# A change to a kernel

A Trainium2 kernel in Tile. Each change is traced through the code before it is run; then its result is given, and at the end why.

## The inputs

From the reference program:

~~~python
D_MODEL = 1024
BATCH = 1
SEQ = 1024
DEPTH = 1
D_MIX = 2 * D_MODEL
CONV_W = D_MIX // 4
CONV_K = 31
RET_W = D_MIX // 4
RET_HEADS = 4
RET_HD = RET_W // RET_HEADS
RET_CHUNK = 128
MLA_W = D_MIX // 2
MLA_HEADS = 8
MLA_V_HD = MLA_W // MLA_HEADS
MLA_NOPE = 128
MLA_ROPE = 64
MLA_Q_RANK = 384
MLA_KV_RANK = 256
ATTN_BLOCK = 128
ROPE_BASE = 10000.0
EPS = 1e-6
OFF_RET = 2 * CONV_W
OFF_QLAT = OFF_RET + 3 * RET_W
OFF_KVLAT = OFF_QLAT + MLA_Q_RANK
OFF_KROPE = OFF_KVLAT + MLA_KV_RANK
OFF_GATE = OFF_KROPE + MLA_ROPE
N_IN = OFF_GATE + D_MIX
SPLIT_POINTS = (OFF_RET, OFF_QLAT, OFF_KVLAT, OFF_KROPE, OFF_GATE)
kernel_name = "hybrid_conv_retention_mla_encoder"
_drawn_inputs = setup_inputs
def setup_inputs(seed: int = 0) -> dict:
    key = jax.random.key(seed)
    ks = jax.random.split(key, 16)
    f32 = jnp.float32
    nrm = lambda k, shape, s: jax.random.normal(k, shape, f32) * s
    base_logit = jnp.log(2.0 ** (5.0 + jnp.arange(RET_HEADS, dtype=f32)) - 1.0)
    return {
        "x": nrm(ks[0], (BATCH, SEQ, D_MODEL), 1.0),
        "norm_g": 1.0 + nrm(ks[1], (DEPTH, D_MODEL), 0.02),
        "w_in": nrm(ks[2], (DEPTH, D_MODEL, N_IN), D_MODEL ** -0.5),
        "conv_dw_w": nrm(ks[3], (DEPTH, CONV_K, CONV_W), CONV_K ** -0.5),
        "conv_dw_b": nrm(ks[4], (DEPTH, CONV_W), 0.02),
        "conv_ln_g": 1.0 + nrm(ks[5], (DEPTH, CONV_W), 0.02),
        "conv_ln_b": nrm(ks[6], (DEPTH, CONV_W), 0.02),
        "ret_decay_logit": base_logit[None, None, :] + nrm(ks[7], (DEPTH, 2, RET_HEADS), 0.1),
        "mla_qa_g": 1.0 + nrm(ks[8], (DEPTH, MLA_Q_RANK), 0.02),
        "mla_w_uq": nrm(ks[9], (DEPTH, MLA_Q_RANK, MLA_HEADS * (MLA_NOPE + MLA_ROPE)), MLA_Q_RANK ** -0.5),
        "mla_kva_g": 1.0 + nrm(ks[10], (DEPTH, MLA_KV_RANK), 0.02),
        "mla_w_ukv": nrm(ks[11], (DEPTH, MLA_KV_RANK, MLA_HEADS * (MLA_NOPE + MLA_V_HD)), MLA_KV_RANK ** -0.5),
        "w_out": nrm(ks[12], (DEPTH, D_MIX, D_MODEL), D_MIX ** -0.5),
        "final_g": 1.0 + nrm(ks[13], (D_MODEL,), 0.02),
    }
def setup_inputs(seed=0):
    import zlib
    import numpy as np
    out = dict(_drawn_inputs(seed))
    spreads = {}
    factors = {'norm_g': 4.117,
     'conv_dw_b': 8.0,
     'conv_ln_g': 8.0,
     'conv_ln_b': 8.0,
     'mla_qa_g': 8.0,
     'mla_kva_g': 8.0,
     'final_g': 2.739}
    for name, (base, spread) in spreads.items():
        noise = np.random.default_rng([zlib.crc32(name.encode()), seed]).standard_normal(out[name].shape)
        drawn = base * np.exp(spread * noise) if base else spread * noise
        out[name] = __import__('jax').numpy.asarray(drawn.astype(out[name].dtype))
    for name, factor in factors.items():
        out[name] = (out[name] * factor).astype(out[name].dtype)
    return out
~~~

## The kernel

This version passes the check below. Parts that the changes do not touch are left out, as marked.

~~~python
from contextlib import ExitStack
import numpy as np
import concourse.bass as bass
import concourse.tile as tile
from concourse import bass_isa, mybir
F32 = mybir.dt.float32
F32R = mybir.dt.float32r
AF = mybir.ActivationFunctionType
ALU = mybir.AluOpType
AX = mybir.AxisListType
ADD, SUB, MUL, MAX = ALU.add, ALU.subtract, ALU.mult, ALU.max
P = 128
S = 1024
D = 1024
KT = D // P
HS = 512
CONV_K = 31
HALO = CONV_K // 2
NC_CONV = 4
RH = 4
C = 128
NCH = S // C
MH = 8
QT = 3
KVT = 2
NG = 16
EPS = 1e-6
KSCALE = 128.0 ** -0.5
SM_SCALE = 192.0 ** -0.5
UW = 256
NU = 21
VH_BUFS = 10
K_BUFS, Q_BUFS = 4, 2
P_BUFS, PT_BUFS = 2, 3
NWA = 5
NYA = 5
LTB = 3
PRO = ["up", "pp", "pp", "pv", "S", "S", "up", "pp"]
MAIN2 = ["pp", "pp"]
BG2 = ["qk", "up", "qk", "up", "qk", "pv"]
T18, T19 = 8, 8
XN = [4, 1, 1, 1, 1, 1, 1, 1]
LASTC = [(0, 0, 256), (1, 0, HS), (0, 256, HS)]
SQD = (7,)
W2_BUFS = 11
NWARM = 12
POOL_SPLIT = range(4, 18)
V_G, V_CW, V_CB, V_LG, V_LB, V_QG, V_KG = 0, 8, 132, 136, 140, 144, 147
NV = 149
def body(tc, xT, x, w_in, w_uqn, w_uqr, w_uk, w_uv, w_out, vecs, decay, final_g,
         t_ret, t_mla, t_idx, t_iota, idm, out):
    nc = tc.nc
    act, dve, pool, pe, sp = nc.scalar, nc.vector, nc.gpsimd, nc.tensor, nc.sync
    def stt(eng, o, a, s, b, op0, op1):
        eng.scalar_tensor_tensor(o, a, s, b, op0=op0, op1=op1)
    def tt(eng, o, a, b, op):
        eng.tensor_tensor(o, a, b, op=op)
    def split_l(eng, lo, src, hi, scale=1.0):
        stt(eng, lo, src, scale, hi.bitcast(F32), MUL, SUB)
    root = ExitStack()
    const = root.enter_context(tc.tile_pool(name="const", bufs=1, side="left"))
    psx = ExitStack()
    psp = [psx.enter_context(tc.tile_pool(name="psum", bufs=1, space=bass.MemoryType.PSUM))]
    PSB = {"qk": 3, "pp": 2, "pv": 1, "up": 2}
    cnt = [0]
    def ps(tag, w=HS):
        cnt[0] += 1
        return psp[0].tile([P, w], F32, name=f"ps{cnt[0]}", tag=tag, bufs=PSB[tag])
    MAIN = ["qk", "pp", "qk", "pp", "qk"]
    BG = ["up", "up", "pv"]
    rr = {"m": 0, "b": 0}
    def ps_main():
        rr["m"] += 1
        return ps(MAIN[rr["m"] % len(MAIN)])
    def ps_bg():
        rr["b"] += 1
        return ps(BG[rr["b"] % len(BG)])
    def mk(pl, shape, dt=F32, tag=None, bufs=None):
        cnt[0] += 1
        kw = {} if bufs is None else {"bufs": bufs}
        return pl.tile(shape, dt, name=f"{tag}{cnt[0]}", tag=tag, **kw)
    r_dram = tc.dram_tile([S], F32, name="r_dram")
    g_dram = [tc.dram_tile([P, S], F32, name=f"g_dram{i}") for i in range(NG)]
    y_dram = [tc.dram_tile([P, S], F32, name=f"y_dram{i}") for i in range(NG)]
    l_dram = [tc.dram_tile([P, S], F32, name=f"l_dram{i}") for i in range(QT + KVT + 1)]
    vec = mk(const, [P, NV], tag="vec")
    rcol = mk(const, [P, KT], tag="rcol")
    eps_c = mk(const, [P, 8], tag="epsc")
    pool.memset(eps_c, -0.5)
    cwh = mk(const, [P, NC_CONV * CONV_K], tag="cwh")
    ones = mk(const, [P, P], tag="ones")
    pool.memset(ones, 1.0)
    def rsqrt_col(o, a, scale, eps):
        pool.tensor_scalar(o, a, scale, eps, op0=MUL, op1=ADD)
        n = o.shape[-1]
        pool.tensor_tensor(o, o, eps_c[:, :n], op=ALU.pow)
    p1x = ExitStack()
    p1 = p1x.enter_context(tc.tile_pool(name="p1", bufs=1, side="left"))
    xH = [mk(p1, [P, S], F32R, tag=f"xH{k}") for k in range(KT)]
    xL = [mk(p1, [P, S], F32R, tag=f"xL{k}") for k in range(KT)]
    rbc = mk(p1, [P, S], tag="rbc")
    r0x = ExitStack()
    r0 = r0x.enter_context(tc.tile_pool(name="r0", bufs=1, side="right"))
    cvx = ExitStack()
    cv = cvx.enter_context(tc.tile_pool(name="cv", bufs=1, side="right"))
    ssx = mk(cv, [P, S], tag="cm")
    def load_x(k, n):
        tf = mk(cv, [P, S + 2 * HALO], tag="hp", bufs=4)[:, :S]
        g = vec[:, V_G + k:V_G + k + 1]
        for i in range(n):
            c = slice(i * S // n, (i + 1) * S // n)
            sp.dma_start(tf[:, c], xT[k * P:(k + 1) * P, c])
            if k == 0 and i == 0:
                pool.dma_start(vec, vecs)
                w0[0][2](0, 1)
            act.activation(xH[k][:, c], tf[:, c], AF.Identity, scale=g)
            split_l(dve, xL[k][:, c], tf[:, c], xH[k][:, c], g)
        xraw.append(tf)
    def sq_x(k):
        tf = xraw[k]
        if k == 0:
            act.activation(ssx, tf, AF.Square)
        else:
            act.activation(tf, tf, AF.Square)
            tt(dve if k in SQD else pool, ssx, ssx, tf, ADD)
    xraw = []
    def load_w(u, g, steps=()):
        hi = mk(p1, [P, 4, UW], F32R, tag="wh", bufs=4)
        lo = mk(p1, [P, 4, UW], F32R, tag="wl", bufs=4)
        t = mk(p1, [P, 4, UW], tag="wraw", bufs=2)
        def piece(a, b):
            sp.dma_start(t[:, a:b], w_in[u, g, :, a:b])
            act.copy(hi[:, a:b], t[:, a:b])
            split_l(dve, lo[:, a:b], t[:, a:b], hi[:, a:b])
        if steps is None:
            return hi, lo, piece
        sp.dma_start(t, w_in[u, g])
        act.copy(hi, t)
        if u in POOL_SPLIT:
            tt(pool, lo, t, hi.bitcast(F32), SUB)
        else:
            split_l(dve, lo, t, hi)
        return hi, lo
    def load_unit(u):
        pr = [load_w(u, 0), load_w(u, 1)]
        return [(pr[k // 4][0][:, k % 4, :], pr[k // 4][1][:, k % 4, :]) for k in range(KT)]
    def mm3(o, sh, sl, mh, ml, first, last, skip=False):
        pe.matmul(o, sh, mh, start=first, stop=False, skip_group_check=skip)
        pe.matmul(o, sh, ml, start=False, stop=False, skip_group_check=skip)
        pe.matmul(o, sl, mh, start=False, stop=last, skip_group_check=skip)
    a_half = {}
    def ev_conv(ci, hp):
        def ev(t, h, o):
            hs = slice(h * HS, (h + 1) * HS)
            if t == 0:
                a = mk(cv, [P, HS], tag="ca", bufs=4)
                dve.tensor_tensor(a, o, rbc[:, hs], op=MUL)
                a_half[ci, h] = a
            else:
                b = mk(cv, [P, HS], tag="cb", bufs=2)
                dve.tensor_tensor(b, o, rbc[:, hs], op=MUL)
                act.activation(b, b, AF.Tanh, scale=0.5)
                stt(dve, hp[:, HALO + h * HS:HALO + (h + 1) * HS], b, 1.0, a_half[ci, h], ADD, MUL)
        return ev
    def ev_gate(gi):
        def ev(t, h, o):
            hs = slice(h * HS, (h + 1) * HS)
            a = mk(p1, [P, HS], tag="ga", bufs=2)
            dve.tensor_tensor(a, o, rbc[:, hs], op=MUL)
            act.activation(a, a, AF.Silu)
            sp.dma_start(g_dram[gi + t][:, hs], a)
        return ev
    gpool = [p1, "ga", 2]
    def ev_gate_t(gi):
        def ev(t, h, o):
            hs = slice(h * HS, (h + 1) * HS)
            a = mk(gpool[0], [P, HS], tag=gpool[1], bufs=gpool[2])
            gpool[:] = gpool[3:] + gpool[:3]
            stt(dve, a, o, 0.5, rbc[:, hs], MUL, MUL)
            act.activation(o, a, AF.Tanh)
            stt(dve, a, o, 1.0, a, ADD, MUL)
            sp.dma_start(g_dram[gi + t][:, hs], a)
        return ev
    bg = []
    def tick(n):
        while n > 0 and bg:
            g = bg.pop(0)
            try:
                next(g)
                n -= 1
                if g in rrobin:
                    bg.append(g)
                else:
                    bg.insert(0, g)
            except StopIteration:
                pass
    rrobin = []
    def drain():
        tick(1 << 30)
    def run_unit(u, w, ev, nxt, per, hook=None):
        res = None
        for t in range(2):
            for h in range(2):
                o = ps(first8.pop(0)) if first8 else ps_main()
                for k in range(KT):
                    if rrobin:
                        tick((k + 1) * per // KT - k * per // KT)
                    wh, wl = w[k]
                    mm3(o, wh[:, t * P:(t + 1) * P], wl[:, t * P:(t + 1) * P],
                        xH[k][:, h * HS:(h + 1) * HS], xL[k][:, h * HS:(h + 1) * HS],
                        k == 0, k == KT - 1)
                if t == 0 and h == 0 and nxt < NU:
                    res = load_unit(nxt)
                ev(t, h, o)
                if not rrobin:
                    tick(per)
                if hook is not None and t == 0 and h == 0:
                    hook()
        return res
# ... lines 220 to 224 left out
    for i in range(NWARM):
        pe.matmul(oz[:, :P], wz, wz, start=True, stop=True)
    w0 = []
    for k in range(KT):
        if k % 4 == 0:
            w0.append(load_w(0, k // 4, None))
        if k == 1:
            w0[0][2](1, 2)
        elif k > 0 and k % 2 == 0:
            w0[k // 4][2](k % 4, k % 4 + 2)
        load_x(k, XN[k])
        wh, wl = w0[k // 4][0][:, k % 4, :], w0[k // 4][1][:, k % 4, :]
        n = S // 4 if XN[k] == 4 else HS
        for h in range(2):
            for c in range(0, HS, n):
                for t in range(2):
                    c0 = h * HS + c
                    mm3(o4[2 * t + h][:, c:c + n], wh[:, t * P:(t + 1) * P], wl[:, t * P:(t + 1) * P],
                        xH[k][:, c0:c0 + n], xL[k][:, c0:c0 + n], k == 0 and c == 0, k == KT - 1, True)
        if k > 0:
            sq_x(k - 1)
    sq_x(KT - 1)
    dve.tensor_scalar(cwh, vec[:, V_CW:V_CB], 0.5, None, op0=MUL)
    wn = load_unit(1)
    hps, accs = [], []
    for i in range(NC_CONV):
        hp = mk(cv, [P, S + 2 * HALO], tag="hp", bufs=4)
        pool.memset(hp[:, :HALO], 0.0)
        pool.memset(hp[:, HALO + S:], 0.0)
        hps.append(hp)
        accs.append(mk(cv, [P, S], tag="acc", bufs=4))
    def row_rsqrt(ss, scale, eps, o, d):
        col = mk(const, [P, KT], tag="rrc", bufs=2)
        c = ps_bg()
        for n in range(KT):
            pe.matmul(c[:, n:n + 1], ss.rearrange("p (q n) -> p n q", n=KT)[:, n, :], ones[:, 0:1], start=True, stop=True)
        dve.tensor_scalar(col, c[:, :KT], scale, eps, op0=MUL, op1=ADD)
        pool.tensor_tensor(col, col, eps_c[:, :KT], op=ALU.pow)
        sp.dma_start(d.rearrange("(p n) -> p n", n=KT), col)
        if o is not None:
            sp.dma_start(o, d.rearrange("(o s) -> o s", o=1).to_broadcast([P, S]))
    row_rsqrt(ssx, 1.0 / D, EPS, rbc, r_dram)
    sp.dma_start(rcol, r_dram.rearrange("(t p) -> p t", p=P))
    dec = mk(const, [P, 8], tag="dec")
    sp.dma_start(dec, decay.to_broadcast([P, 8]))
    lg = mk(const, [P, 8], tag="lg")
    e1 = mk(const, [P, 8], tag="e1")
    e2 = mk(const, [P, 8], tag="e2")
    e3 = mk(const, [P, 8], tag="e3")
    act.activation(e1, dec, AF.Abs)
    act.activation(e1, e1, AF.Exp, scale=-1.0)
    dve.tensor_scalar(e2, e1, 2.0, None, op0=ADD)
    dve.reciprocal(e2, e2)
    dve.tensor_tensor(e1, e1, e2, op=MUL)
    dve.tensor_tensor(e2, e1, e1, op=MUL)
    NT = 9
    dve.memset(e3, 1.0 / (2 * NT + 1))
    for i in range(NT - 1, -1, -1):
        dve.tensor_tensor(e3, e3, e2, op=MUL)
        dve.tensor_scalar(e3, e3, 1.0 / (2 * i + 1), None, op0=ADD)
    dve.tensor_tensor(e3, e3, e1, op=MUL)
    dve.tensor_scalar(dec, dec, 0.0, None, op0=ALU.min)
    stt(dve, lg, e3, -2.0, dec, MUL, ADD)
    cr_dram = tc.dram_tile([S], F32, name="cr_dram")
    cm = mk(cv, [P, S], tag="cm")
    va = mk(cv, [P, S], tag="va")
    def conv_gen(ci):
        hp, acc = hps[ci], accs[ci]
        wv = cwh[:, ci * CONV_K:(ci + 1) * CONV_K]
        dve.tensor_scalar(acc, hp[:, 0:S], wv[:, 0:1], vec[:, V_CB + ci:V_CB + ci + 1], op0=MUL, op1=ADD)
        yield
        for j in range(1, CONV_K):
            stt(dve, acc, hp[:, j:j + S], wv[:, j:j + 1], acc, MUL, ADD)
            yield
        if ci > 0:
            tt(dve, cm, accs[0] if ci == 1 else cm, acc, ADD)
            yield
# ... lines 302 to 337 left out
        wn = run_unit(u, wn, ev_conv(u, hps[u]), u + 1, 3)
# ... lines 339 to 341 left out
        wn = run_unit(u, wn, ev_gate(2 * (u - 4)), u + 1, 4)
    i2 = mk(const, [P, P], tag="i2")
    sp.dma_start(i2, idm[1])
    lss = mk(cv, [P, S], tag="lss")
    lsk = mk(cv, [P, S], tag="lsk")
    def ev_lat(i0):
        def ev(t, h, o):
            i = i0 + t
            hs = slice(h * HS, (h + 1) * HS)
            a = mk(cv, [P, HS], tag="ca", bufs=4)
            tt(dve, a, o, rbc[:, hs], MUL)
            sp.dma_start(l_dram[i][:, hs], a)
            if i < 5:
                dst = lss if i < QT else lsk
                if i in (0, QT):
                    act.activation(dst[:, hs], a, AF.Square)
                else:
                    sq = mk(cv, [P, HS], tag="cb", bufs=2)
                    act.activation(sq, a, AF.Square)
                    tt(pool, dst[:, hs], dst[:, hs], sq, ADD)
        return ev
    for u in range(8, 11):
        wn = run_unit(u, wn, ev_lat(2 * (u - 8)), u + 1, 4)
    lq_dram = tc.dram_tile([S], F32, name="lq_dram")
    lk_dram = tc.dram_tile([S], F32, name="lk_dram")
    for ss, n, d in ((lss, 384.0, lq_dram), (lsk, 256.0, lk_dram)):
        row_rsqrt(ss, 1.0 / n, EPS, None, d)
    def trig(pl, tag):
        c, s_ = mk(pl, [P, S], tag=tag, bufs=2), mk(pl, [P, S], tag=tag, bufs=2)
        sp.dma_start(c, t_ret[0])
        sp.dma_start(s_, t_ret[1])
        tt(pool, c, c, rbc, MUL)
        tt(pool, s_, s_, rbc, MUL)
        return c, s_
    def ev_rope(dst, tr, tmp):
        cosr, sinr = tr
        def ev(t, h, o):
            hs = slice(h * HS, (h + 1) * HS)
            a, b = tmp()
            dve.tensor_tensor(a, o, cosr[:, hs], op=MUL)
            dve.tensor_tensor(b[0:64], o[64:128], sinr[64:128, hs], op=MUL)
            dve.tensor_tensor(b[64:128], o[0:64], sinr[0:64, hs], op=MUL)
            tt(pool, dst[:, t, hs], a, b, ADD)
        return ev
    def run_v(u, w, nxt, vN, per):
        res = None
        for sp2 in range(4):
            o = ps_main()
            for j in range(2):
                st = 2 * sp2 + j
                for k in range(KT):
                    kk_ = j * KT + k
                    if rrobin:
                        tick((kk_ + 1) * per // 16 - kk_ * per // 16)
                    mm3(o[:, j * UW:(j + 1) * UW], xH[k][:, st * P:(st + 1) * P], xL[k][:, st * P:(st + 1) * P],
                        w[k][0], w[k][1], k == 0, k == KT - 1)
            if sp2 == 0 and nxt < NU:
                res = load_unit(nxt)
            for j in range(2):
                st = 2 * sp2 + j
                act.activation(vN[:, st, :], o[:, j * UW:(j + 1) * UW], AF.Identity, scale=rcol[:, st:st + 1])
            if not rrobin:
                tick(per)
        return res
    kT, qT, vN = [None, None], [None, None], [None, None]
    kT[0], qT[0] = mk(r0, [P, 2, S], tag="k0"), mk(r0, [P, 2, S], tag="q0")
    vN[0] = mk(r0, [P, NCH, UW], tag="v0")
    tr0 = trig(cv, "xn")
    tmp0 = lambda: (mk(cv, [P, HS], tag="ca", bufs=4), mk(cv, [P, HS], tag="ca", bufs=4))
    wn = run_unit(11, wn, ev_rope(kT[0], tr0, tmp0), 12, 4)
    wn = run_unit(12, wn, ev_rope(qT[0], tr0, tmp0), 13, 4)
    wn = run_v(13, wn, 14, vN[0], 4)
    wn = run_unit(14, wn, ev_gate_t(8), 15, 6)
    drain()
    cvx.close()
    rtx = ExitStack()
    rt = rtx.enter_context(tc.tile_pool(name="rt", bufs=1, reuse_waits="tile", side="right"))
    kT[1], qT[1] = mk(rt, [P, 2, S], tag="k1"), mk(rt, [P, 2, S], tag="q1")
    vN[1] = mk(rt, [P, NCH, UW], tag="v1")
    tr1 = trig(rt, "b4")
    ident = mk(const, [P, P], tag="ident")
    sp.dma_start(ident, idm[0])
    def w2():
        return mk(rt, [P, HS], tag="w2", bufs=W2_BUFS)
    big = {"n": 0, "tile": None, "t": 0}
    def w2r(h):
        if h < 2:
            return mk(rt, [P, HS], F32R, tag="w2", bufs=W2_BUFS)
        i = big["n"] % 4
        big["n"] += 1
        if i == 0:
            big["t"] = (big["t"] + 1) % 3
            big["tile"] = mk(r0, [P, 2, S], F32R, tag=("v0", "k0", "q0")[big["t"]])
        return big["tile"][:, i // 2, i % 2 * HS:(i % 2 + 1) * HS]
# ... lines 436 to 443 left out
    act.activation(gC, lg, AF.Exp, scale=float(C))
# ... lines 445 to 460 left out
        for hf in range(2):
# ... lines 462 to 495 left out
        for hf in range(2):
# ... lines 497 to 551 left out
    wn = run_unit(15, wn, ev_rope(kT[1], tr1, tmp1), 16, 5)
    wn = run_unit(16, wn, ev_rope(qT[1], tr1, tmp1), 17, 5)
    wn = run_v(17, wn, 18, vN[1], 5)
    rrobin += [ret_gen(2), ret_gen(3)]
    bg += rrobin[1:]
    wn = run_unit(18, wn, ev_gate_t(10), 19, T18)
    wn = run_unit(19, wn, ev_gate_t(12), 20, T19)
    def hook():
        drain()
        rtx.close()
        r0x.close()
        fin = root.enter_context(tc.tile_pool(name="fin", bufs=1, reuse_waits="tile", side="right"))
        la = latx.enter_context(tc.tile_pool(name="la", bufs=1, reuse_waits="tile", side="right"))
        wt = wtx.enter_context(tc.tile_pool(name="wt", bufs=1, reuse_waits="tile", side="right"))
        late.extend([fin, la, wt])
        lx = lxx.enter_context(tc.tile_pool(name="lx", bufs=1, reuse_waits="tile", side="right"))
        late.append(lx)
        gpool[:] = [wt, "xr", 1, wt, "xs", 1]
    late, latx, wtx, lxx = [], ExitStack(), ExitStack(), ExitStack()
    wn = run_unit(20, wn, ev_gate_t(14), 21, 14, hook)
    fin, la, wt, lx = late
    lH = [mk(la, [P, S], F32R, tag=f"lH{i}") for i in range(5)]
    lL = [mk(la, [P, S], F32R, tag=f"lL{i}") for i in range(5)]
    def wload(src, n, w, tag):
        r = mk(wt, [P, HS], tag="wr", bufs=2)[:, :n * w].rearrange("p (n w) -> p n w", n=n)
        hi = mk(wt, [P, n, w], F32R, tag="wh" + tag)
        lo = mk(wt, [P, n, w], F32R, tag="wl" + tag)
        sp.dma_start(r, src)
        act.copy(hi, r)
        split_l(dve, lo, r, hi)
        return hi, lo
    def lw_k(h):
        return wload(w_uk[h], KVT, P, "k")
    def lw_q(h):
        return wload(w_uqn[h], QT, P, "q")
    def lw_r(p):
        return wload(w_uqr[p], QT, P, "r")
    def lw_v(p):
        return wload(w_uv[p], KVT, 256, "v")
    W = {("k", 0): lw_k(0), ("v", 0): lw_v(0)}
    W["r", 0] = lw_r(0)
    W["q", 0] = lw_q(0)
    def half(i):
        return slice(i * HS, (i + 1) * HS)
    def row_bc(pl, tag, d, h):
        t = mk(pl, [P, HS], tag=tag)
        sp.dma_start(t, d[half(h)].rearrange("(o s) -> o s", o=1).to_broadcast([P, HS]))
        return t
    krt, rows = [], {}
    def lat_rows(h):
        rows[1, h] = row_bc(fin, "rb", lk_dram, h)
        rows[0, h] = row_bc(wt, "xh", lq_dram, h)
    def lat(i, h):
        pl, tag, n = LT.pop(0)
        LT.append((pl, tag, n))
        t = mk(pl, [P, HS], tag=tag, bufs=n)
        sp.dma_start(t, l_dram[i][:, half(h)])
        g = vec[:, V_QG + i:V_QG + i + 1]
        tt(dve, t, t, rows[int(i >= QT), h], MUL)
        act.activation(lH[i][:, half(h)], t, AF.Identity, scale=g)
        split_l(dve, lL[i][:, half(h)], t, lH[i][:, half(h)], g)
    LT = [(lx, "lt", LTB)] * LTB + [(fin, "osb", 2), (fin, "g", 2)] * 2
    lat_rows(0)
    for i in range(QT + KVT):
        lat(i, 0)
    for h in range(2):
        t, tk = mk(lx, [P, HS], tag="kr", bufs=2), mk(fin, [P, HS], tag="g" if h else "osb", bufs=2)
        sp.dma_start(t, l_dram[5][:, half(h)])
        sp.dma_start(tk, t_mla[2][:, half(h)])
        tt(pool, t, t, tk, MUL)
        krt.append(t)
    p1x.close()
    psx.close()
    psp[0] = root.enter_context(tc.tile_pool(name="psa", bufs=1, space=bass.MemoryType.PSUM, reuse_waits="tile"))
# ... lines 626 to 628 left out
    at = atx.enter_context(tc.tile_pool(name="at", bufs=1, reuse_waits="tile", side="left"))
# ... lines 630 to 632 left out
    PRO_ = list(PRO)
    def sc(tag, bufs, dt=F32):
        return mk(at, [P, HS], dt, tag=tag, bufs=bufs)
    def g_kr():
        for h in range(2):
            o = ps_up()
            pe.matmul(o, i2, krt[h], start=True, stop=True)
            act.copy(K2[0:64, half(h)], o[0:64])
            act.copy(K3[64:128, half(h)], o[64:128])
            split_l(dve, K2[64:128, half(h)], o[64:128], K3[64:128, half(h)])
            split_l(dve, K3[0:64, half(h)], o[0:64], K2[0:64, half(h)])
    def ps_up():
        tag = PRO_.pop(0) if PRO_ else "up"
        return ps(tag, 2 * HS)[:, :HS] if tag == "S" else ps(tag)
    def up3(w, lat, n, hf):
        o = ps_up()
        for k in range(n):
            mm3(o, w[0][:, k, :], w[1][:, k, :], lH[lat + k][:, half(hf)], lL[lat + k][:, half(hf)], k == 0, k == n - 1)
        return o
    def g_k(h, hf):
        o = up3(W["k", h], QT, KVT, hf)
        hi, lo = sc("kH", K_BUFS, F32R), sc("kL", K_BUFS, F32R)
        act.copy(hi, o)
        split_l(dve, lo, o, hi)
        kk[h, hf] = hi, lo
    def g_q(h, hf):
        o = up3(W["q", h], 0, QT, hf)
        hi, lo = sc("qH", Q_BUFS, F32R), sc("qL", Q_BUFS, F32R)
        act.activation(hi, o, AF.Identity, scale=SM_SCALE)
        split_l(dve, lo, o, hi, SM_SCALE)
        qq[h, hf] = hi, lo
    rst = {}
    def g_r(p, hf):
        o = up3(W["r", p], 0, QT, hf)
        xr = mk(wt, [P, HS], tag="xr")
        xs = mk(wt, [P, HS], tag="xs")
        cs = [mk(wt, [P, HS], tag=g) for g in ("cosm", "sinm")]
        for i in range(2):
            sp.dma_start(cs[i], t_mla[i][:, half(hf)])
        act.copy(xr, o)
        for q in range(4):
            s0 = (q ^ 1) * 32
            sp.dma_start(xs[q * 32:(q + 1) * 32], xr[s0:s0 + 32])
        rst[p, hf] = xr, xs, cs
    def g_r2(p, hf):
        xr, xs, cs = rst.pop((p, hf))
        tt(pool, xr, xr, cs[0], MUL)
        tt(pool, xs, xs, cs[1], MUL)
        tt(pool, xr, xr, xs, ADD)
        xh = mk(wt, [P, HS], F32R, tag="xh")
        act.copy(xh, xr)
        a, b = sc("QA", 2, F32R), sc("QB", 3, F32R)
        split_l(dve, a[0:64], xr[0:64], xh[0:64])
        split_l(dve, b[0:64], xr[64:128], xh[64:128])
        act.copy(a[64:128], xh[0:64].bitcast(F32))
        act.copy(b[64:128], xh[64:128].bitcast(F32))
        q2[2 * p, hf], q2[2 * p + 1, hf] = a, b
    def g_v(p, i):
        wh, wl = W["v", p]
        o = ps_up()
        for j in range(2):
            st = 2 * i + j
            for k in range(KVT):
                ss = slice(st * P, (st + 1) * P)
                mm3(o[:, j * 256:(j + 1) * 256], lH[QT + k][:, ss], lL[QT + k][:, ss], wh[:, k, :], wl[:, k, :],
                    k == 0, k == KVT - 1)
        for j in range(2):
            kt = 2 * i + j
            oj = o[:, j * 256:(j + 1) * 256]
            hi = mk(at, [P, 256], F32R, tag="vH", bufs=VH_BUFS)
            lo = mk(at, [P, 256], F32R, tag="vL", bufs=VH_BUFS)
            act.copy(hi, oj)
            split_l(dve, lo, oj, hi)
            vv[p, kt] = hi, lo
    class Unit:
        def __init__(self, u):
            self.h, self.qh = u // 2, u % 2
            self.rs = mk(at, [P, 4], tag="rs", bufs=2)
            self.p = []
            self.PT = [None, None]
        def qk(self, i):
            t, j = i // 2, i % 2
            if j == 0:
                self.S = ps("S", 2 * HS)
            kh, kl = kk[self.h, j]
            qh, ql = qq[self.h, self.qh]
            Q2 = q2[self.h, self.qh]
            ts = slice(t * P, (t + 1) * P)
            o = self.S[:, half(j)]
            pe.matmul(o, qh[:, ts], kh, start=True, stop=False)
            pe.matmul(o, qh[:, ts], kl, start=False, stop=False)
            pe.matmul(o, ql[:, ts], kh, start=False, stop=False)
            pe.matmul(o, Q2[:, ts], K2[:, half(j)], start=False, stop=False)
            pe.matmul(o, Q2[:, ts], K3[:, half(j)], start=False, stop=True)
            if j == 1:
                nm = mk(at, [P, 1], tag="nm", bufs=4)
                dve.tensor_reduce(nm, self.S, axis=AX.X, op=MAX, negate=True)
                p = mk(at, [P, S], tag="P", bufs=P_BUFS)
                act.activation(p, self.S, AF.Exp, bias=nm, accum_out=self.rs[:, t:t + 1])
                self.p.append(p)
        def tr(self, t, j):
            if t == 0:
                self.PT[j] = [mk(at, [P, 4, HS], F32R, tag=g, bufs=PT_BUFS) for g in ("PH", "PL")]
            ph, pl = (v[:, :, t * P:(t + 1) * P] for v in self.PT[j])
            o = ps("pp")
            for c in range(4):
                pe.transpose(o[:, c * P:(c + 1) * P], self.p[t][:, (4 * j + c) * P:(4 * j + c + 1) * P], ident)
            o = o.rearrange("p (c q) -> p c q", c=4)
            act.copy(ph, o)
            split_l(dve, pl, o, ph)
        def norm(self):
            i = self.h * 2 + self.qh
            self.g = mk(fin, [P, HS], tag="g", bufs=2)
            sp.dma_start(self.g, g_dram[8 + self.h][:, half(self.qh)])
            dve.reciprocal(self.rs, self.rs)
            d = tc.dram_tile([HS], F32, name=f"rs_dram{i}")
            sp.dma_start(d.rearrange("(t p) -> p t", p=P), self.rs)
            rb = mk(fin, [P, HS], tag="rb", bufs=1)
            sp.dma_start(rb, d.rearrange("(o s) -> o s", o=1).to_broadcast([P, HS]))
            tt(pool, self.g, self.g, rb, MUL)
        def pvs(self, q):
            if q == 0:
                self.pv = ps("pv")
            p, c = self.h // 2, (self.h % 2) * P
            ph, pl = self.PT[q // 2]
            for i in range(2 * q, 2 * q + 2):
                vh, vl = vv[p, i]
                mm3(self.pv, vh[:, c:c + P], vl[:, c:c + P], ph[:, i % 4], pl[:, i % 4], i == 0, i == 7)
        def fin(self):
            o = mk(fin, [P, HS], tag="osb", bufs=2)
            tt(dve, o, self.pv, self.g, MUL)
            sp.dma_start(y_dram[8 + self.h][:, half(self.qh)], o)
    tail = ExitStack()
    tail.enter_context(tc.manual_schedule(engines={mybir.EngineType.PE}))
    lat_rows(1)
    g_r(0, 0)
    g_k(0, 0)
    g_v(0, 0)
    g_v(0, 1)
    lat(3, 1)
    lat(4, 1)
    g_r2(0, 0)
    g_kr()
    g_q(0, 0)
    g_k(0, 1)
    for i in range(QT):
        lat(i, 1)
    lxx.close()
    def ld(kind, i, f):
        return lambda: W.update({(kind, i): f(i)})
    def slot_plan(u):
        p, r = u // 4, u % 4
        a, b = 2 * p, 2 * p + 1
        last = p == MH // 2 - 1
        if r == 0:
            d = {0: [lambda: g_q(a, 1)], 1: [lambda: g_k(b, 0)], 2: [ld("q", b, lw_q)],
                 6: [lambda: g_v(p, 1)], 7: [lambda: g_v(p, 2)]}
            if not last:
                d[3] = [ld("r", p + 1, lw_r)]
            if p == 0:
                d[0].insert(0, ld("k", b, lw_k))
                d[1].insert(0, lambda: g_r(0, 1))
                d[3] = [lambda: g_r2(0, 1)] + d[3]
                d[6] = [lambda: g_v(0, 2)]
                d[7] = [lambda: g_v(0, 3)]
            return d
        if r == 1:
            d = {0: [lambda: g_v(p, 3)], 1: [lambda: g_q(b, 0)], 6: [lambda: g_k(b, 1)]}
            if p == 0:
                del d[0]
            if not last:
                d[2] = [ld("v", p + 1, lw_v)]
                d[7] = [lambda: g_r(p + 1, 0)]
            return d
        if r == 2:
            d = {0: [lambda: g_q(b, 1)]}
            if not last:
                d[0].append(ld("k", a + 2, lw_k))
                d[1] = [lambda: g_r2(p + 1, 0)]
                d[2] = [ld("q", a + 2, lw_q)]
                d[6] = [lambda: g_k(a + 2, 0)]
                d[7] = [lambda: g_k(a + 2, 1)]
            return d
        if last:
            return {}
        return {0: [ld("k", b + 2, lw_k), lambda: g_r(p + 1, 1)], 1: [lambda: g_q(a + 2, 0)],
                3: [lambda: g_r2(p + 1, 1)], 6: [lambda: g_v(p + 1, 0)]}
    fg_y = {}
    NUN = 2 * MH
    def wo_mm(st, k, c, a=0, b=HS):
        yh, yl = fg_y[st // 4, k]
        ss = slice((st % 4) * P, (st % 4 + 1) * P)
        cs = slice(c * HS + a, c * HS + b)
        mm3(ob[st % 4][c][:, a:b], yh[:, ss], yl[:, ss], woH[k][:, cs], woL[k][:, cs], k == 0, k == NG - 1, st == 7)
    prev = None
    for u in range(NUN):
        cur = Unit(u)
        plan = slot_plan(u)
        if u == NUN - 2:
            for f in plan.pop(0):
                f()
            wtx.close()
            latx.close()
            pax = ExitStack()
            pa = pax.enter_context(tc.tile_pool(name="pa", bufs=1, reuse_waits="tile", side="right"))
            woH = [mk(pa, [P, D], F32R, tag=f"woH{k}") for k in range(NWA)]
            woL = [mk(pa, [P, D], F32R, tag=f"woL{k}") for k in range(NWA)]
            rp = [pa, 1, 1]
            def wo_load(k):
                t = mk(rp[0], [P, D], tag="wor", bufs=rp[1])
                sp.dma_start(t, w_out[k * P:(k + 1) * P, :])
                act.copy(woH[k], t)
                split_l(dve, woL[k], t, woH[k])
            def y_load(hf, k):
                if rp[0] is not pa and k % 2:
                    t = mk(fin, [P, HS], tag="g", bufs=2)
                else:
                    t = mk(rp[0], [P, HS], tag="yr", bufs=rp[2])
                pool_ = pa if k % 8 < NYA else rp[0]
                hi = mk(pool_, [P, HS], F32R, tag=f"yh{k % 8}")
                lo = mk(pool_, [P, HS], F32R, tag=f"yl{k % 8}")
                sp.dma_start(t, y_dram[k][:, half(hf)])
                act.copy(hi, t)
                split_l(dve, lo, t, hi)
                fg_y[hf, k] = hi, lo
            plan = {3 + k: [lambda k=k: wo_load(k), lambda k=k: y_load(0, k)] for k in range(NWA)}
        if u == NUN - 1:
            ob = [None, None, None, [None, ps("up")]]
            plan = {i: [lambda k=k: wo_mm(3, k, 1)] for k, i in enumerate((0, 1, 6, 7, 7))}
            plan[7].append(lambda: wo_mm(3, 3, 1))
        for i in range(8):
            cur.qk(i)
            q = (i - 3) % 8
            if i >= 3:
                cur.tr(q // 2, q % 2)
            elif prev:
                prev.tr(q // 2, q % 2)
            if prev and i == 0:
                prev.norm()
            if prev and 2 <= i < 6:
                prev.pvs(i - 2)
            if prev and i == 5:
                prev.fin()
            for f in plan.get(i, []):
                f()
        prev = cur
    SB = [("S",), ("S",), ("pp", "pp"), ("pv", "up")]
    def bank_pair(i):
        if i < 2:
            o = ps("S", 2 * HS)
            return [o[:, half(c)] for c in range(2)]
        return [ps(a) for a in SB[i]]
    prev.norm()
    prev.tr(2, 1)
    ob[0] = bank_pair(0)
    for k in range(NWA):
        for c in range(2):
            wo_mm(0, k, c)
    prev.tr(3, 0)
    prev.tr(3, 1)
    ob[1] = bank_pair(1)
    for k in range(NWA):
        for c in range(2):
            wo_mm(1, k, c)
    for q in range(4):
        prev.pvs(q)
    prev.fin()
    atx.close()
    pb = root.enter_context(tc.tile_pool(name="pb", bufs=1, reuse_waits="tile", side="left"))
    rp[:] = [pb, 2, 2]
    woH += [mk(pb, [P, D], F32R, tag=f"woH{k}") for k in range(NWA, NG)]
    woL += [mk(pb, [P, D], F32R, tag=f"woL{k}") for k in range(NWA, NG)]
    fg = mk(pb, [P, D], tag="fg")
    for k in range(NWA, 8):
        wo_load(k)
        y_load(0, k)
    ob[2] = bank_pair(2)
    for k in range(NWA):
        for c in range(2):
            wo_mm(2, k, c)
    ob[3][0] = ps("pv")
    for k in range(NWA):
        wo_mm(3, k, 0)
    for k in range(NWA, 8):
        for st in range(4):
            for c in range(2):
# ... lines 919 to 972 left out
def _tables():
    f = np.float32
    pos = np.arange(S, dtype=f)
    def cs(dim):
        inv = (f(1.0) / (f(10000.0) ** (np.arange(0, dim, 2, dtype=f) / f(dim)))).astype(f)
        ang = (pos[:, None] * inv[None, :]).astype(f)
        ang = np.concatenate([ang, ang], axis=-1)
        return np.cos(ang).astype(f), np.sin(ang).astype(f)
# ... lines 981 to 985 left out
    ss = s * sg
# ... lines 987 to 995 left out
    e2 = np.tile(np.eye(64, dtype=f), (2, 2))
    idm = np.stack([eye, e2])
# ... lines 998 to 1015 left out
    def pt(v):
        return np.ascontiguousarray(v.reshape(-1, 128).T)
    def kp(v, w):
        return v.reshape(-1, P, v.shape[1] // w, w).transpose(2, 1, 0, 3)
# ... lines 1020 to 1025 left out
    t_ret, t_mla, t_idx, t_iota, idm = _tables()
    res = dict(
        xT=x.T, x=x, w_in=a["w_in"][0][:, _cols()].reshape(2, 4, P, NU, UW).transpose(3, 0, 2, 1, 4),
        w_uqn=kp(uq[:, :, :128].reshape(384, 1024), P), w_uqr=kp(uq[:, :, 128:].reshape(384, 512), P),
        w_uk=kp(ukv[:, :, :128].reshape(256, 1024), P), w_uv=kp(ukv[:, :, 128:].reshape(256, 1024), 256),
# ... lines 1031 to 1034 left out
def kernel(**inputs):
# ... lines 1036 to 1040 left out
    for name, v in arrays.items():
        feeds[f"in_{name}_dram"] = v
        args[name] = nc.dram_tensor(f"in_{name}_dram", v.shape, mybir.dt.from_np(v.dtype), kind="ExternalInput").ap()
    o = nc.dram_tensor("out_0_dram", (S, D), F32, kind="ExternalOutput").ap()
# ... lines 1045 to 1049 left out
~~~

## The check

Each version is built for the chip and then run in the instruction-level simulator with its race detector on. The run must end, and the outputs must be finite and agree with the reference within bounds. A version can fail by a data race, a semaphore race, a deadlock, NaN or inf, wrong values, a read of memory that it has not written, or a refusal by the build. The simulator fills memory that was never written with NaN and refuses most reads of bytes that still belong to an earlier tile. Tile gives a tile its slot at its first write; tiles of one tag take their slots in the order in which the code first writes them, while other ready work may be reordered; a deadlock over slots is found when the kernel is built.

## Change 1, to the kernel above

~~~diff
--- before.py
+++ after.py
@@ -41,10 +41,9 @@
 T18, T19 = 8, 8
 XN = [4, 1, 1, 1, 1, 1, 1, 1]
 LASTC = [(0, 0, 256), (1, 0, HS), (0, 256, HS)]
-SQD = (7,)
 W2_BUFS = 11
 NWARM = 12
-POOL_SPLIT = range(4, 18)
+MAN = {mybir.EngineType.Activation, mybir.EngineType.DVE}
 V_G, V_CW, V_CB, V_LG, V_LB, V_QG, V_KG = 0, 8, 132, 136, 140, 144, 147
 NV = 149
 def body(tc, xT, x, w_in, w_uqn, w_uqr, w_uk, w_uv, w_out, vecs, decay, final_g,
@@ -105,7 +104,7 @@
     cv = cvx.enter_context(tc.tile_pool(name="cv", bufs=1, side="right"))
     ssx = mk(cv, [P, S], tag="cm")
     def load_x(k, n):
-        tf = mk(cv, [P, S + 2 * HALO], tag="hp", bufs=4)[:, :S]
+        tf = mk(cv, [P, S + 2 * HALO], tag="hp", bufs=4)[:, :S] if k < 4 else mk(cv, [P, S], tag="acc", bufs=4)
         g = vec[:, V_G + k:V_G + k + 1]
         for i in range(n):
             c = slice(i * S // n, (i + 1) * S // n)
@@ -122,7 +121,7 @@
             act.activation(ssx, tf, AF.Square)
         else:
             act.activation(tf, tf, AF.Square)
-            tt(dve if k in SQD else pool, ssx, ssx, tf, ADD)
+            tt(dve, ssx, ssx, tf, ADD)
     xraw = []
     def load_w(u, g, steps=()):
         hi = mk(p1, [P, 4, UW], F32R, tag="wh", bufs=4)
@@ -136,10 +135,7 @@
             return hi, lo, piece
         sp.dma_start(t, w_in[u, g])
         act.copy(hi, t)
-        if u in POOL_SPLIT:
-            tt(pool, lo, t, hi.bitcast(F32), SUB)
-        else:
-            split_l(dve, lo, t, hi)
+        split_l(dve, lo, t, hi)
         return hi, lo
     def load_unit(u):
         pr = [load_w(u, 0), load_w(u, 1)]
@@ -241,9 +237,8 @@
                     c0 = h * HS + c
                     mm3(o4[2 * t + h][:, c:c + n], wh[:, t * P:(t + 1) * P], wl[:, t * P:(t + 1) * P],
                         xH[k][:, c0:c0 + n], xL[k][:, c0:c0 + n], k == 0 and c == 0, k == KT - 1, True)
-        if k > 0:
-            sq_x(k - 1)
-    sq_x(KT - 1)
+    for k in range(KT):
+        sq_x(k)
     dve.tensor_scalar(cwh, vec[:, V_CW:V_CB], 0.5, None, op0=MUL)
     wn = load_unit(1)
     hps, accs = [], []
@@ -253,18 +248,23 @@
         pool.memset(hp[:, HALO + S:], 0.0)
         hps.append(hp)
         accs.append(mk(cv, [P, S], tag="acc", bufs=4))
-    def row_rsqrt(ss, scale, eps, o, d):
-        col = mk(const, [P, KT], tag="rrc", bufs=2)
+    def row_rsqrt(ss, scale, eps, o, d, col=None):
+        if col is None:
+            col = mk(const, [P, KT], tag="rrc", bufs=2)
         c = ps_bg()
         for n in range(KT):
-            pe.matmul(c[:, n:n + 1], ss.rearrange("p (q n) -> p n q", n=KT)[:, n, :], ones[:, 0:1], start=True, stop=True)
+            pe.matmul(c[:, n:n + 1], ss[:, n * P:(n + 1) * P], ones[:, 0:1], start=True, stop=True)
         dve.tensor_scalar(col, c[:, :KT], scale, eps, op0=MUL, op1=ADD)
         pool.tensor_tensor(col, col, eps_c[:, :KT], op=ALU.pow)
-        sp.dma_start(d.rearrange("(p n) -> p n", n=KT), col)
+        pe.transpose(c[:KT, P:2 * P], col, ident)
+        row = mk(cv, [P, HS], tag="cb", bufs=2)[:KT, :P]
+        act.copy(row, c[:KT, P:2 * P])
+        sp.dma_start(d.rearrange("(n p) -> n p", p=P), row)
         if o is not None:
             sp.dma_start(o, d.rearrange("(o s) -> o s", o=1).to_broadcast([P, S]))
-    row_rsqrt(ssx, 1.0 / D, EPS, rbc, r_dram)
-    sp.dma_start(rcol, r_dram.rearrange("(t p) -> p t", p=P))
+    ident = mk(const, [P, P], tag="ident")
+    sp.dma_start(ident, idm[0])
+    row_rsqrt(ssx, 1.0 / D, EPS, rbc, r_dram, rcol)
     dec = mk(const, [P, 8], tag="dec")
     sp.dma_start(dec, decay.to_broadcast([P, 8]))
     lg = mk(const, [P, 8], tag="lg")
@@ -361,7 +361,7 @@
                     tt(pool, dst[:, hs], dst[:, hs], sq, ADD)
         return ev
     for u in range(8, 11):
-        wn = run_unit(u, wn, ev_lat(2 * (u - 8)), u + 1, 4)
+        wn = run_unit(u, wn, ev_lat(2 * (u - 8)), u + 1, 2)
     lq_dram = tc.dram_tile([S], F32, name="lq_dram")
     lk_dram = tc.dram_tile([S], F32, name="lk_dram")
     for ss, n, d in ((lss, 384.0, lq_dram), (lsk, 256.0, lk_dram)):
@@ -408,9 +408,9 @@
     vN[0] = mk(r0, [P, NCH, UW], tag="v0")
     tr0 = trig(cv, "xn")
     tmp0 = lambda: (mk(cv, [P, HS], tag="ca", bufs=4), mk(cv, [P, HS], tag="ca", bufs=4))
-    wn = run_unit(11, wn, ev_rope(kT[0], tr0, tmp0), 12, 4)
-    wn = run_unit(12, wn, ev_rope(qT[0], tr0, tmp0), 13, 4)
-    wn = run_v(13, wn, 14, vN[0], 4)
+    wn = run_unit(11, wn, ev_rope(kT[0], tr0, tmp0), 12, 3)
+    wn = run_unit(12, wn, ev_rope(qT[0], tr0, tmp0), 13, 3)
+    wn = run_v(13, wn, 14, vN[0], 3)
     wn = run_unit(14, wn, ev_gate_t(8), 15, 6)
     drain()
     cvx.close()
@@ -419,8 +419,6 @@
     kT[1], qT[1] = mk(rt, [P, 2, S], tag="k1"), mk(rt, [P, 2, S], tag="q1")
     vN[1] = mk(rt, [P, NCH, UW], tag="v1")
     tr1 = trig(rt, "b4")
-    ident = mk(const, [P, P], tag="ident")
-    sp.dma_start(ident, idm[0])
     def w2():
         return mk(rt, [P, HS], tag="w2", bufs=W2_BUFS)
     big = {"n": 0, "tile": None, "t": 0}
@@ -572,25 +570,24 @@
     fin, la, wt, lx = late
     lH = [mk(la, [P, S], F32R, tag=f"lH{i}") for i in range(5)]
     lL = [mk(la, [P, S], F32R, tag=f"lL{i}") for i in range(5)]
-    def wload(src, n, w, tag):
+    WSRC = {"k": (w_uk, KVT, P), "q": (w_uqn, QT, P), "r": (w_uqr, QT, P), "v": (w_uv, KVT, 256)}
+    W, WR = {}, {}
+    def w_dma(tag, i):
+        src, n, w = WSRC[tag]
         r = mk(wt, [P, HS], tag="wr", bufs=2)[:, :n * w].rearrange("p (n w) -> p n w", n=n)
+        sp.dma_start(r, src[i])
+        WR[tag, i] = r
+    def w_cv(tag, i):
+        src, n, w = WSRC[tag]
+        r = WR.pop((tag, i))
         hi = mk(wt, [P, n, w], F32R, tag="wh" + tag)
         lo = mk(wt, [P, n, w], F32R, tag="wl" + tag)
-        sp.dma_start(r, src)
         act.copy(hi, r)
         split_l(dve, lo, r, hi)
-        return hi, lo
-    def lw_k(h):
-        return wload(w_uk[h], KVT, P, "k")
-    def lw_q(h):
-        return wload(w_uqn[h], QT, P, "q")
-    def lw_r(p):
-        return wload(w_uqr[p], QT, P, "r")
-    def lw_v(p):
-        return wload(w_uv[p], KVT, 256, "v")
-    W = {("k", 0): lw_k(0), ("v", 0): lw_v(0)}
-    W["r", 0] = lw_r(0)
-    W["q", 0] = lw_q(0)
+        W[tag, i] = hi, lo
+    for t_ in "kvrq":
+        w_dma(t_, 0)
+        w_cv(t_, 0)
     def half(i):
         return slice(i * HS, (i + 1) * HS)
     def row_bc(pl, tag, d, h):
@@ -727,9 +724,11 @@
             if j == 1:
                 nm = mk(at, [P, 1], tag="nm", bufs=4)
                 dve.tensor_reduce(nm, self.S, axis=AX.X, op=MAX, negate=True)
-                p = mk(at, [P, S], tag="P", bufs=P_BUFS)
-                act.activation(p, self.S, AF.Exp, bias=nm, accum_out=self.rs[:, t:t + 1])
-                self.p.append(p)
+                self.nm = nm
+        def ex(self, t):
+            p = mk(at, [P, S], tag="P", bufs=P_BUFS)
+            act.activation(p, self.S, AF.Exp, bias=self.nm, accum_out=self.rs[:, t:t + 1])
+            self.p.append(p)
         def tr(self, t, j):
             if t == 0:
                 self.PT[j] = [mk(at, [P, 4, HS], F32R, tag=g, bufs=PT_BUFS) for g in ("PH", "PL")]
@@ -740,15 +739,19 @@
             o = o.rearrange("p (c q) -> p c q", c=4)
             act.copy(ph, o)
             split_l(dve, pl, o, ph)
-        def norm(self):
-            i = self.h * 2 + self.qh
+        def rec(self):
             self.g = mk(fin, [P, HS], tag="g", bufs=2)
             sp.dma_start(self.g, g_dram[8 + self.h][:, half(self.qh)])
             dve.reciprocal(self.rs, self.rs)
-            d = tc.dram_tile([HS], F32, name=f"rs_dram{i}")
-            sp.dma_start(d.rearrange("(t p) -> p t", p=P), self.rs)
+        def norm(self):
+            d = tc.dram_tile([HS], F32, name=f"rs_dram{self.h * 2 + self.qh}")
+            c = ps("pp")
+            pe.transpose(c[:4, :P], self.rs, ident)
+            row = mk(at, [4, P], tag="rr", bufs=1)
+            act.copy(row, c[:4, :P])
+            pool.dma_start(d.rearrange("(t p) -> t p", p=P), row)
             rb = mk(fin, [P, HS], tag="rb", bufs=1)
-            sp.dma_start(rb, d.rearrange("(o s) -> o s", o=1).to_broadcast([P, HS]))
+            pool.dma_start(rb, d.rearrange("(o s) -> o s", o=1).to_broadcast([P, HS]))
             tt(pool, self.g, self.g, rb, MUL)
         def pvs(self, q):
             if q == 0:
@@ -764,59 +767,56 @@
             sp.dma_start(y_dram[8 + self.h][:, half(self.qh)], o)
     tail = ExitStack()
     tail.enter_context(tc.manual_schedule(engines={mybir.EngineType.PE}))
+    inner = ExitStack()
+    if MAN:
+        inner.enter_context(tc.manual_schedule(engines=MAN))
+    g_kr()
+    w_dma("k", 1)
     lat_rows(1)
-    g_r(0, 0)
     g_k(0, 0)
     g_v(0, 0)
+    lat(3, 1)
     g_v(0, 1)
-    lat(3, 1)
     lat(4, 1)
-    g_r2(0, 0)
-    g_kr()
+    g_r(0, 0)
     g_q(0, 0)
     g_k(0, 1)
+    w_cv("k", 1)
+    w_dma("q", 1)
+    g_r2(0, 0)
     for i in range(QT):
         lat(i, 1)
     lxx.close()
-    def ld(kind, i, f):
-        return lambda: W.update({(kind, i): f(i)})
     def slot_plan(u):
         p, r = u // 4, u % 4
         a, b = 2 * p, 2 * p + 1
-        last = p == MH // 2 - 1
+        more = p < MH // 2 - 1
+        D_ = lambda t, i: [lambda: w_dma(t, i)]
+        C_ = lambda t, i: [lambda: w_cv(t, i)]
         if r == 0:
-            d = {0: [lambda: g_q(a, 1)], 1: [lambda: g_k(b, 0)], 2: [ld("q", b, lw_q)],
-                 6: [lambda: g_v(p, 1)], 7: [lambda: g_v(p, 2)]}
-            if not last:
-                d[3] = [ld("r", p + 1, lw_r)]
             if p == 0:
-                d[0].insert(0, ld("k", b, lw_k))
-                d[1].insert(0, lambda: g_r(0, 1))
-                d[3] = [lambda: g_r2(0, 1)] + d[3]
-                d[6] = [lambda: g_v(0, 2)]
-                d[7] = [lambda: g_v(0, 3)]
+                d = {0: [lambda: g_q(a, 1)], 1: [lambda: g_r(0, 1)], 2: [lambda: g_v(0, 2)], 3: [lambda: g_v(0, 3)],
+                     4: [lambda: g_k(b, 0)] + C_("q", b), 6: [lambda: g_r2(0, 1)]}
+            else:
+                d = {0: [lambda: g_q(a, 1)], 1: [lambda: g_k(b, 0)], 4: C_("q", b), 6: [lambda: g_v(p, 1)],
+                     7: [lambda: g_v(p, 2)]}
+            if more:
+                d[5] = D_("r", p + 1)
             return d
         if r == 1:
-            d = {0: [lambda: g_v(p, 3)], 1: [lambda: g_q(b, 0)], 6: [lambda: g_k(b, 1)]}
-            if p == 0:
-                del d[0]
-            if not last:
-                d[2] = [ld("v", p + 1, lw_v)]
-                d[7] = [lambda: g_r(p + 1, 0)]
+            d = {1: [lambda: g_q(b, 0)], 6: [lambda: g_k(b, 1)]}
+            if p:
+                d[0] = [lambda: g_v(p, 3)]
+            if more:
+                d.update({2: C_("r", p + 1), 3: D_("v", p + 1), 5: D_("k", a + 2), 7: [lambda: g_r(p + 1, 0)]})
             return d
+        if not more:
+            return {0: [lambda: g_q(b, 1)]} if r == 2 else {}
         if r == 2:
-            d = {0: [lambda: g_q(b, 1)]}
-            if not last:
-                d[0].append(ld("k", a + 2, lw_k))
-                d[1] = [lambda: g_r2(p + 1, 0)]
-                d[2] = [ld("q", a + 2, lw_q)]
-                d[6] = [lambda: g_k(a + 2, 0)]
-                d[7] = [lambda: g_k(a + 2, 1)]
-            return d
-        if last:
-            return {}
-        return {0: [ld("k", b + 2, lw_k), lambda: g_r(p + 1, 1)], 1: [lambda: g_q(a + 2, 0)],
-                3: [lambda: g_r2(p + 1, 1)], 6: [lambda: g_v(p + 1, 0)]}
+            return {0: [lambda: g_q(b, 1)], 2: C_("v", p + 1), 3: D_("q", a + 2), 4: C_("k", a + 2), 5: D_("k", b + 2),
+                    6: C_("q", a + 2) + [lambda: g_r2(p + 1, 0), lambda: g_k(a + 2, 0)], 7: [lambda: g_k(a + 2, 1)]}
+        return {0: [lambda: g_r(p + 1, 1)], 1: [lambda: g_q(a + 2, 0)], 2: C_("k", b + 2), 3: D_("q", b + 2),
+                6: [lambda: g_r2(p + 1, 1), lambda: g_v(p + 1, 0)]}
     fg_y = {}
     NUN = 2 * MH
     def wo_mm(st, k, c, a=0, b=HS):
@@ -838,37 +838,58 @@
             woH = [mk(pa, [P, D], F32R, tag=f"woH{k}") for k in range(NWA)]
             woL = [mk(pa, [P, D], F32R, tag=f"woL{k}") for k in range(NWA)]
             rp = [pa, 1, 1]
-            def wo_load(k):
+            def wo_dma(k):
                 t = mk(rp[0], [P, D], tag="wor", bufs=rp[1])
                 sp.dma_start(t, w_out[k * P:(k + 1) * P, :])
+                return t
+            def wo_cv(k, t):
                 act.copy(woH[k], t)
                 split_l(dve, woL[k], t, woH[k])
-            def y_load(hf, k):
+            def y_dma(hf, k):
                 if rp[0] is not pa and k % 2:
                     t = mk(fin, [P, HS], tag="g", bufs=2)
                 else:
                     t = mk(rp[0], [P, HS], tag="yr", bufs=rp[2])
+                sp.dma_start(t, y_dram[k][:, half(hf)])
+                return t
+            def y_cv(hf, k, t):
                 pool_ = pa if k % 8 < NYA else rp[0]
                 hi = mk(pool_, [P, HS], F32R, tag=f"yh{k % 8}")
                 lo = mk(pool_, [P, HS], F32R, tag=f"yl{k % 8}")
-                sp.dma_start(t, y_dram[k][:, half(hf)])
                 act.copy(hi, t)
                 split_l(dve, lo, t, hi)
                 fg_y[hf, k] = hi, lo
-            plan = {3 + k: [lambda k=k: wo_load(k), lambda k=k: y_load(0, k)] for k in range(NWA)}
+            def wo_load(k):
+                wo_cv(k, wo_dma(k))
+            def y_load(hf, k):
+                y_cv(hf, k, y_dma(hf, k))
+            raw = {}
+            def dma_k(k):
+                raw[k] = wo_dma(k), y_dma(0, k)
+            def cv_k(k):
+                w_, y_ = raw.pop(k)
+                wo_cv(k, w_)
+                y_cv(0, k, y_)
+            plan = {1: [lambda: dma_k(0)]}
+            for k in range(NWA):
+                plan[3 + k] = [lambda k=k: cv_k(k)] + ([lambda k=k: dma_k(k + 1)] if k < NWA - 1 else [])
         if u == NUN - 1:
             ob = [None, None, None, [None, ps("up")]]
             plan = {i: [lambda k=k: wo_mm(3, k, 1)] for k, i in enumerate((0, 1, 6, 7, 7))}
             plan[7].append(lambda: wo_mm(3, 3, 1))
         for i in range(8):
             cur.qk(i)
+            if prev and i == 0:
+                prev.rec()
+            if prev and i == 1:
+                prev.norm()
             q = (i - 3) % 8
             if i >= 3:
                 cur.tr(q // 2, q % 2)
             elif prev:
                 prev.tr(q // 2, q % 2)
-            if prev and i == 0:
-                prev.norm()
+            if i % 2:
+                cur.ex(i // 2)
             if prev and 2 <= i < 6:
                 prev.pvs(i - 2)
             if prev and i == 5:
@@ -882,8 +903,9 @@
             o = ps("S", 2 * HS)
             return [o[:, half(c)] for c in range(2)]
         return [ps(a) for a in SB[i]]
+    prev.rec()
+    prev.tr(2, 1)
     prev.norm()
-    prev.tr(2, 1)
     ob[0] = bank_pair(0)
     for k in range(NWA):
         for c in range(2):
@@ -897,6 +919,7 @@
     for q in range(4):
         prev.pvs(q)
     prev.fin()
+    inner.close()
     atx.close()
     pb = root.enter_context(tc.tile_pool(name="pb", bufs=1, reuse_waits="tile", side="left"))
     rp[:] = [pb, 2, 2]
~~~

### Trace

1. Hunks in order.
 - Constants: `SQD` and `POOL_SPLIT` go; `MAN` names Activation and DVE.
 - `load_x`: tiles 4..7 move from tag "hp" to "acc" (4 slots each).
 - `sq_x`: all adds go to DVE and run after the whole k loop.
 - `load_w`: the low part always uses `split_l(dve, ...)`.
 - `row_rsqrt`: contiguous slices, a PE transpose into `c[:KT, P:2 * P]`, a "cb" row, and a DRAM view `(n p)`. `ident` is loaded earlier, and `rcol` is computed directly.
 - Tick counts fall in units 8 to 13.
 - `wload` is split into `w_dma` and `w_cv` (tag "wr", 2 slots).
 - `Unit`: `ex` is separate, and `norm` is split into `rec` and `norm` with a transpose through "pp" and row tag "rr".
 - The prologue is reordered inside `manual_schedule(engines=MAN)`; `slot_plan` is rewritten.
 - Output-weight and y loads are split into DMA and conversion; `inner.close()` comes before `atx.close()`.

2. x tiles. Tiles k=0..3 take the four "hp" slots and k=4..7 the four "acc" slots. The later `hps` memsets and `accs` writes come after `sq_x(0..7)` in the code, so each slot's old readers are already emitted. `ssx` is first written by the Square of k=0 and then added to for k=1..7. No x slot is asked for twice before its last reader. This closes.

3. `row_rsqrt` values. For n=0, the stationary `ss[:, 0:128]` against `ones[:, 0:1]` gives c[p,0] as the sum for s=p. For n=7 it gives s=896+p. So col[p,n] holds s=128n+p, exactly the layout `rcol[:, st:st + 1]` expects in `run_v`. The transpose takes [128,8] to [8,128], and `d.rearrange("(n p) -> n p", p=P)` stores s=128n+p in order.
 The transpose shares a bank with c. It reads `col`, which follows the DVE read of `c[:, :KT]`, and the ACT copy follows the transpose. Its operands are SBUF fp32 and its output is PSUM. The Trainium skill's PSUM page says a `first_mm` write clears bits over the bank but not data, and nothing accumulates there afterwards. `ident` is filled by `sp.dma_start(ident, idm[0])` before this first use. This closes.

4. Ticks. `drain()` still precedes `cvx.close()`, so all generators finish. Whether the tail of the convolution now interleaves differently with tag "xn" rests on conv_post, which is left out.

5. Steady attention loop, P slots (`P_BUFS` = 2). `ex(0)` at i=1 comes after `prev.tr(3,0)`. p[2] is written at i=5, and p[0] was last read by `tr(0,1)` at i=4. p[3] is written at i=7, and p[1] was last read at i=6. The next unit's p[0] at i=1 needs p[2], last read by `tr(2,1)` at i=0. Its p[1] at i=3 needs p[3], last read at i=2. Every release is emitted earlier.
 PT slots (3): at i=4 the new PT[1] needs prev's PT[0], last read by `pvs(1)` at i=3. This closes.
 `rs` (2 slots): `ex(0)` of u needs the tile of u-2, which was read in `norm` during u-1 at i=1. `self.S` is read by `ex` before the next `qk` replaces it. These close.

6. `norm`: `pe.transpose(c[:4, :P], self.rs, ident)` takes [128,4] to [4,128], and the "(t p)" view restores s=128t+p. "rr" has one slot, whose former DMA reader is emitted a unit earlier. `rec` at i=0 runs the reciprocal before the transpose at i=1. `ps("pp")` at i=1 is consumed by `act.copy(row, ...)` at once. This closes.

7. "wr" slots and W keys. `w_dma("k", 1)` is emitted in the prologue and converted before `w_dma("q", 1)`; ("q",1) is converted at u=0, i=4, and r is fetched at i=5. `w_cv("k", 1)` follows `g_k(0, 1)`, the last reader of k0. In u=2, v is converted at i=2, q fetched at i=3, k converted at i=4, and k fetched again at i=5, so at most two raw tiles live at once. `w_cv("q", 1)` at u=0, i=4 follows `g_q(0, 1)` at i=0. These close.

8. The prologue now has ACT and DVE in manual order as well as PE. A slot wait is safe there only if all readers of the old tile are emitted before the new tile's first write. PSUM: g_kr takes up and pp; g_k pp; g_v pv and S; g_r S; g_q up; g_k pp. That is eight calls against eight entries of `PRO`, each drained before its tag recurs.

9. SBUF one-slot tags in `wt` (opened with `bufs=1`). Question: who holds "xh" when `g_r2(0, 0)` writes it? `lat_rows(1)` runs `rows[0, h] = row_bc(wt, "xh", lq_dram, h)`, and `row_bc` calls `mk(pl, [P, HS], tag=tag)` with no bufs. So rows[0,1] owns the only "xh" slot from its DMA onward. Its readers are `tt(dve, t, t, rows[int(i >= QT), h], MUL)` for i=0,1,2 at h=1. Those come from `for i in range(QT): lat(i, 1)`, emitted after `g_r2(0, 0)`. The earlier `lat(3, 1)` and `lat(4, 1)` read rows[1,1] in tag "rb" instead, so they release nothing here.

10. The cycle, followed on the engines. `g_r2(0, 0)` emits `xh = mk(wt, [P, HS], F32R, tag="xh")` and `act.copy(xh, xr)`, whose first write waits for the release of rows[0,1]. Next on DVE comes `split_l(dve, a[0:64], xr[0:64], xh[0:64])`, which waits for that copy. The DVE multiply of `lat(0, 1)`, a reader of rows[0,1], stands behind this split in DVE's manual order. So the copy waits for the release, the release for the three multiplies, the multiplies for the splits, and the splits for the copy.

11. Could it open? Taking xh before rows[0,1] is excluded, because tiles of one tag are first written in code order and `lat_rows(1)` is earlier. A second slot is excluded, since `wt` has `bufs=1` and neither call overrides it. `MAN` is a non-empty set, so `if MAN:` enters the manual block, and `inner.close()` comes only after the attention loop.
 Before the change the same emission order existed, but only PE was manual. DVE could schedule the three ready latent multiplies ahead of the blocked splits, which freed "xh". PE needed neither at that point: `g_q(0, 0)` and `g_k(0, 1)` use lH[0..2] half 0 and lH[3..4] half 1. The added engines in `MAN` remove that escape.

12. Remaining places. In the u=14 plan, "wor" and "yr" have one slot each; `cv_k(k)` precedes `dma_k(k + 1)`, so they alternate properly. `wo_load` and `y_load` keep their old effect. `g_kr` comes first and reads `krt` and `i2`, both issued earlier. Nothing here fails sooner.

13. Weighing. The arithmetic changes, layouts and loop slots hold. The cycle on tag "xh" is present on every schedule that respects manual ACT and DVE order, and it is met while slots are assigned at build. The forecast is a deadlock found by the build, with the hidden conv_post interleaving only a lesser possibility.

Verdict before the run: it deadlocks (chance of passing: 5 in 100).

### Result

The version deadlocked.

~~~text
DeadlockException: Deadlock detected!
Tile g777_5150 (needed by I-5151, InstDMACopy from kernel.py::744) is waiting for a slot of tag 'g' of pool 'fin' (bufs=2); all of that tag's slots are held by g680_4711, g726_4926.
Tile wr701_4808 (needed by I-4809, InstDMACopy from kernel.py::578) is waiting for a slot of tag 'wr' of pool 'wt' (bufs=2); all of that tag's slots are held by wr622_4470, wr669_4662.
Tile cosm722_4910 (needed by I-4912, InstDMACopy from kernel.py::668) is waiting for a slot of tag 'cosm' of pool 'wt' (bufs=1); all of that tag's slots are held by cosm639_4541.
Tile sinm723_4911 (needed by I-4913, InstDMACopy from kernel.py::668) is waiting for a slot of tag 'sinm' of pool 'wt' (bufs=1); all of that tag's slots are held by sinm640_4542.
Tile xh623_4475 (needed by I-4476, InstTensorCopy from kernel.py::680) is waiting for a slot of tag 'xh' of pool 'wt' (bufs=1); all of that tag's slots are held by xh593_4355.
If the tiles on a line above must be live at the same time, raise bufs= for their tag or give some of them another tag.
  line 1068, in kernel: with tile.TileContext(nc, schedule_with_timeline_sim=True) as tc:
~~~

## Trying a fix

Steps 9 and 10 found this fault. The message's last tile line confirms it: xh623_4475, the copy in `g_r2(0, 0)`, waits for xh593_4355, the row tile from `lat_rows(1)`, in the one-slot tag. The other lines stand downstream. The three latent calls must precede `g_r2(0, 0)`.

~~~diff
--- before.py
+++ after.py
@@ -784,7 +784,7 @@
     w_cv("k", 1)
     w_dma("q", 1)
-    g_r2(0, 0)
     for i in range(QT):
         lat(i, 1)
+    g_r2(0, 0)
     lxx.close()
     def slot_plan(u):
~~~

All readers of the row tile now precede the write of "xh" in manual DVE order, so its release depends on nothing behind it. No byte or slot is added, and unit 0 still gets its Q2 operands before `cur.qk(0)`. The raw weight, K, Q, QA, QB and V slots, recounted through `slot_plan`, free in time. The remaining risk is a fault hidden by the deadlock, in the omitted lines or the manual block. Chance of passing: 85 in 100.

The patched version passed the check.

The pass confirms the order on "xh" and that nothing in the omitted lines stopped the build; the patched version was not run on a chip. The write of "xh" is an ACT instruction and has no place in DVE's order; what the patch does is put the three DVE multiplies ahead of the DVE splits that wait for that write. The patch cures the fault for the check and keeps `MAN` whole. It gives up the rope work of `g_r2(0, 0)` ahead of `lat(0, 1)` to `lat(2, 1)`. "The three latent calls must precede `g_r2(0, 0)`" is too strong: a separate tag for the second row would also break the cycle.

## Why change 1 failed

The rule is tile lifetime in shared slots, given by the code and the message: when an engine's order is manual, no instruction that waits for a slot, or for another instruction that waits for it, may stand in that order ahead of a reader that the slot's release needs. Steps 9 to 11 apply it to ACT and DVE. In the earlier kernel only PE was manual, so DVE could run the latent multiplies first.

On a chip. The build stops while the instructions are being ordered, so no program exists and nothing reaches a chip.

The trace in hindsight. The forecast was right, by the real cause. Steps 9 and 10 decided it, and step 11 named what protected the earlier kernel. The "only if" of step 8 is too strict: a reader emitted after the new tile's first write need not close a cycle; it closes one if it, or something it needs, is held in a manual order behind that write or behind an instruction that depends on it. Recounted and held: eight `ps_up` calls against eight entries of `PRO`, two "P" slots, three "PH"/"PL" slots, two "wr" slots.

Step 4 left conv_post open, and step 13 ranked it as a lesser possibility. The patched version has the same printed tick counts and `drain()`, so its pass settles that doubt for the simulator's check. It does the same for the layouts of step 3 and the loop slots of steps 5 to 7.

To carry over. When a change puts an engine under a manual schedule, look in every tag for readers of the old tile that are emitted after the first write that needs its slot, including tiles that borrow the tag for another purpose, as the latent row did with `xh`. For each such reader, check that neither it nor anything it needs is held in a manual order behind that write or behind an instruction that waits for it, on the same engine or another. Emitting all the readers first is enough, but it is not always needed.
